# One modulated decoder layer: gated attention, convolution branch and gated feed-forward

A Trainium2 kernel in Tile, and a series of changes to it. Each change is traced through the code, then its result is given.

The kernel processes 512 tokens of width 1024 through a mixer with four attention heads and a depthwise convolution branch, and then through a gated feed-forward network. TensorE forms the products in PSUM banks. Most fp32 operands are split into a high and a low part by ScalarE and by VectorE or GpSimd, and `mm3` adds three products of these parts. Columns 16 to 47 of `mod` are sums of products of rows of `adaT` with `cb`; `ada_load` fetches these rows on the ScalarE queue and `ada_op` sums them on VectorE. Tiles come from pools whose tags have a limited number of slots, the framework orders every pair of conflicting accesses, and `in_order()` also keeps VectorE, ScalarE and GpSimd in program order through the middle of the mixer's output projection.

## The inputs

The reference program's inputs, by name, type and shape:

~~~text
x: float32 [1, 512, 1024]
c: float32 [1, 1024]
ada_w: float32 [1, 1024, 6144]
ada_b: float32 [1, 6144]
mix_pre_g: float32 [1, 1024]
mix_post_g: float32 [1, 1024]
w_in: float32 [1, 1024, 6152]
qk_conv_w: float32 [1, 4, 2048]
qk_conv_b: float32 [1, 2048]
igate_b: float32 [1, 4]
fgate_b: float32 [1, 4]
ml_norm_g: float32 [1, 1024]
cv_dw_w: float32 [1, 31, 1024]
cv_dw_b: float32 [1, 1024]
cv_ln_g: float32 [1, 1024]
cv_ln_b: float32 [1, 1024]
w_out: float32 [1, 2048, 1024]
ffn_pre_g: float32 [1, 1024]
ffn_post_g: float32 [1, 1024]
ffn_up: float32 [1, 1024, 5632]
ffn_conv_w: float32 [1, 3, 5632]
ffn_conv_b: float32 [1, 5632]
ffn_down: float32 [1, 2816, 1024]
~~~

## The kernel

This version passes the check below. Parts that the changes do not touch are left out, as marked.

~~~python
from contextlib import ExitStack, contextmanager
import numpy as np
import concourse.bass as bass
import concourse.tile as tile
from concourse import mybir
from concourse._compat import with_exitstack
from concourse.masks import make_identity
F32 = mybir.dt.float32
F32R = mybir.dt.float32r
BF16 = mybir.dt.bfloat16
AF = mybir.ActivationFunctionType
ALU = mybir.AluOpType
PSUM = bass.MemoryType.PSUM
P = 128
D = 1024
T = 512
KT = D // P
NT = T // P
H = 4
DH = 256
DFF = 2816
NF = DFF // P
CK = 31
LATER = 100000
EPS = 1e-6
SLOTS = 44
ADAS = 2
SIDE = 5
CVS = 4
WSLOTS = 20
RAWS = 2
VEC = {}
# ... lines 33 to 40 left out
NVEC = _n
MIX = [*range(6), *range(8, 12), 6, 7]
PAIRS = [(12, 13), (14, 15)]
@with_exitstack
def decoder_layer(ctx, tc, w_glu0, x, xT, c, adaT, vecs, w_glu, w_qko, w_v0, w_v, w_out, w_os, w_up, w_down, out):
    nc = tc.nc
    V, S, G, PE = nc.vector, nc.scalar, nc.gpsimd, nc.tensor
    const = ctx.enter_context(tc.tile_pool(name="const", bufs=1))
    slots = ctx.enter_context(tc.tile_pool(name="slots", bufs=SLOTS))
    wpool = ctx.enter_context(tc.tile_pool(name="wpool", bufs=WSLOTS))
    raws = ctx.enter_context(tc.tile_pool(name="raws", bufs=RAWS))
    upool = ctx.enter_context(tc.tile_pool(name="upool", bufs=1))
    dram = ctx.enter_context(tc.tile_pool(name="dram", bufs=1, space=bass.MemoryType.DRAM))
    adas = ctx.enter_context(tc.tile_pool(name="adas", bufs=ADAS))
    vpool = ctx.enter_context(tc.tile_pool(name="vpool", bufs=2))
    cvs = ctx.enter_context(tc.tile_pool(name="cvs", bufs=CVS))
    small = ctx.enter_context(tc.tile_pool(name="small", bufs=6))
    psum = ctx.enter_context(tc.tile_pool(name="psum", bufs=1, space=PSUM))
    @contextmanager
    def in_order():
        traced = nc.cur_bb.bb.instructions
        first = traced[-1]
        yield
        a = next(i for i in reversed(range(len(traced))) if traced[i] is first) + 1
        last = {}
        for ins in traced[a:]:
            if ins.engine in (V.engine, S.engine, G.engine):
                if ins.engine in last:
                    tc.add_manual_dep(ins, last[ins.engine].name, mybir.DependencyInfo(mybir.DependencyClass.NoSync, mybir.DependencyReason.DATA),
                                      reason="program order")
                last[ins.engine] = ins
    def slot(name, dt=F32):
        return slots.tile([P, T], dt, tag="t", name=name)
    def mmbank(name):
        return psum.tile([P, T], F32, tag="mm", bufs=4, name=name)
    def atbank(name):
        return psum.tile([P, T], F32, tag="at", bufs=2, name=name)
    cspool = tc.tile_pool(name="cspool", bufs=1, space=PSUM)
    cps = cspool.__enter__().tile([P, D], F32, name="cps")
    cvpool = []
    def cvbank(name):
        return cvpool[0].tile([P, T], F32, tag="cv", name=name)
    ident = const.tile([P, P], F32, name="ident")
    make_identity(nc, ident)
    ones = const.tile([P, P], F32, name="ones")
    V.memset(ones, 1.0)
    tri = const.tile([P, P], F32, name="tri")
    G.affine_select(out=tri, in_=ones, pattern=[[1, P]], compare_op=ALU.is_ge, fill=0.0, base=0, channel_multiplier=-1)
    cmask = const.tile([P, P], F32, name="cmask")
    V.memset(cmask, 0.0)
    G.affine_select(out=cmask, in_=cmask, pattern=[[1, P]], compare_op=ALU.is_ge, fill=1e30, base=0, channel_multiplier=-1)
    zero = const.tile([P, 1], F32, name="zero")
    V.memset(zero, 0.0)
    mhalf = const.tile([P, NT], F32, name="mhalf")
    V.memset(mhalf, -0.5)
    vec = const.tile([P, NVEC], F32, name="vec")
    cb = const.tile([P, D], F32, name="cb")
    crow = slots.tile([P, T], F32, tag="t", name="crow"), slots.tile([P, T], F32, tag="t", name="crow")
    for hf in range(2):
        nc.sync.dma_start(crow[hf][:1, :], c[hf * T : (hf + 1) * T].rearrange("(a n) -> a n", a=1))
    xn = [[slot(f"xn{tt}_{hf}") for hf in range(2)] for tt in range(NT)]
    for tt in range(NT):
        for hf in range(2):
            (nc.scalar if hf else nc.sync).dma_start(xn[tt][hf], x[tt * P : (tt + 1) * P, hf * T : (hf + 1) * T])
    FIRST = VEC["mix_pre_g"][1]
    def vcol(name, i):
        a = VEC[name][0] + i
        return vec[:, a : a + 1]
    def vcols(name, i, n):
        a = VEC[name][0] + i
        return vec[:, a : a + n]
    for hf in range(2):
        PE.matmul(cps[:, hf * T : (hf + 1) * T], ones[:1, :], crow[hf][:1, :], start=True, stop=True)
    first_silu = const.tile([P, 1], F32, name="first_silu")
    S.activation(first_silu, zero, AF.Silu)
    mod = const.tile([P, 48], F32, name="mod")
    spare = []
    def ada_load(i, asked=None):
        j = (i - 30) % 5
        if j < 4 and 30 <= i < 39:
            r = spare[0][:, 2 * j : 2 * j + 2, :].rearrange("p j t -> p (j t)")
        elif i == 26:
            r = vpool.tile([P, 2 * T + 8], F32, tag="vh", name=f"ada_{i}")[:, :D]
        else:
            r = adas.tile([P, D], F32, tag="ada", name=f"ada_{i}")
        d = nc.scalar.dma_start(r, adaT[i // 2][:, (i % 2) * D : (i % 2 + 1) * D])
        if asked is not None:
            tc.add_manual_dep(d.ins, asked.ins.name, mybir.DependencyInfo(mybir.DependencyClass.NoSync, mybir.DependencyReason.DATA),
                              reason="order on ScalarE")
        ada_rows[i] = r
    ada_rows = {}
    def ada_block(i, behind, asked=None):
        ada_load(i, asked)
        ada_op(i, behind)
    def ada_op(i, behind):
        r = ada_rows[i]
        junk = small.tile([P, D], BF16, tag="junk", bufs=1, name=f"junk_{i}")
        t = V.scalar_tensor_tensor(out=junk, in0=r, scalar=1.0, in1=cb, op0=ALU.mult, op1=ALU.mult, accum_out=mod[:, i : i + 1])
        tc.add_manual_dep(t.ins, behind.ins.name, mybir.DependencyInfo(mybir.DependencyClass.NoSync, mybir.DependencyReason.DATA),
                          reason="order on VectorE")
    def ada_done(a, b):
        V.tensor_tensor(out=mod[:, a:b], in0=mod[:, a:b], in1=vcols("ada_b", a, b - a), op=ALU.add)
    def w_split(src, name, pool=None, tag="w", eng=None, pin=None):
        n = src.shape[1]
        pool = pool or wpool
        hi = pool.tile([P, T], F32R, tag=tag, name=f"{name}h")
        lo = pool.tile([P, T], F32R, tag=tag, name=f"{name}l")
        S.activation(hi[:, :n], src, AF.Copy)
        op = (eng or G).tensor_tensor(out=lo[:, :n], in0=src, in1=hi[:, :n].bitcast(F32), op=ALU.subtract)
        if pin is not None:
            behind(op, pin)
        return hi, lo
    def w_load(view, name, pool=None, tag="w"):
        n = view.shape[1]
        r = raws.tile([P, 2048], F32, tag="raw", name=name)
        nc.sync.dma_start(r[:, :n], view)
        return [w_split(r[:, a : min(a + T, n)], f"{name}_{a}", pool, tag) for a in range(0, n, T)]
    def blk(pieces, b):
        hi, lo = pieces[b // 4]
        a = (b % 4) * P
        return hi[:, a : a + P], lo[:, a : a + P]
    def mm3(ps, a, b, start, stop, onto=False):
        for n, (x, y) in enumerate(((a[0], b[0]), (a[0], b[1]), (a[1], b[0]))):
            PE.matmul(ps, x, y, start=start and n == 0, stop=stop and n == 2, skip_group_check=onto)
    def colsum(acc, n, name):
        ps = atbank(name)
# ... lines 167 to 174 left out
    def rms_bcast(ps, n, scale, name, bank=atbank):
        m = n // P
        t = small.tile([P, NT], F32, tag="rt", name=f"{name}_t")
        V.tensor_scalar(out=t[:, :m], in0=ps[:, :m], scalar1=scale, scalar2=EPS, op0=ALU.mult, op1=ALU.add)
        r = small.tile([P, NT], F32, tag="rr", name=f"{name}_r")
        G.tensor_tensor(out=r[:, :m], in0=t[:, :m], in1=mhalf[:, :m], op=ALU.pow)
        return bcast(r, n, f"{name}_b", bank)
    def rms_factor(acc, n, scale, name):
        return rms_bcast(colsum(acc, n, f"{name}_s"), n, scale, name)
    RD = float(D) ** 0.5
    first = []
    def first_load(k):
        r = raws.tile([P, 2048], F32, tag="raw", name=f"ada{k}")
# ... lines 188 to 195 left out
    TURNED = KT // 2
# ... lines 197 to 205 left out
    for tt in range(NT):
        xsq = small.tile([P, 2], F32, tag="adap", name=f"xsq{tt}")
        S.activation(xjunks[0], xn[tt][0], AF.Square, accum_out=xsq[:, :1])
        V.scalar_tensor_tensor(out=xjunks[1], in0=xn[tt][1], scalar=1.0, in1=xn[tt][1], op0=ALU.mult, op1=ALU.mult, accum_out=xsq[:, 1:])
        if tt == 1:
            S.activation(cb, cps, AF.Silu)
            cspool.__exit__(None, None, None)
            cvpool.append(ctx.enter_context(tc.tile_pool(name="cvpool", bufs=2, space=PSUM)))
        if tt:
            x_turn(tt - 1, last)
        last = small.tile([P, 2], F32, tag="gsk", name=f"xs{tt}")
# ... lines 217 to 222 left out
    def ada_sum(k, i):
        if i == 0:
            part[k] = small.tile([P, 2], F32, tag="adap", name=f"adap{k}")
        junk = small.tile([P, D], BF16, tag="junk", bufs=1, name=f"junk{k}_{i}")
# ... lines 227 to 230 left out
    bp1 = const.tile([P, KT], F32, name="bp1")
    V.tensor_scalar(out=bp1, in0=vcols("ada_b", 0, 2 * KT).rearrange("p (j two) -> p j two", two=2)[:, :, 0], scalar1=1.0, scalar2=None,
                    op0=ALU.add)
    g32 = const.tile([P, KT], F32, name="g32")
# ... lines 235 to 241 left out
    def u_tiles(name):
        hi = upool.tile([P, KT, T], F32R, tag="uh", name=f"{name}h")
        lo = upool.tile([P, KT, T], F32R, tag="ul", name=f"{name}l")
        return hi, lo, [(hi[:, j, :], lo[:, j, :]) for j in range(KT)]
    _, _, u = u_tiles("u")
    def make_u(j, src, n, gs, sh, rb, hi, lo, name):
        t = slots.tile([P, T], F32, tag="t", name=f"{name}t")[:, :n]
# ... lines 249 to 254 left out
    def glu_weights(i):
        glu_w[i] = w_load(w_glu[i], f"wglu{i}")
    banks0 = [mmbank(f"glu{i}") if i < 4 else atbank(f"glu{i}") if i < 6 else cvbank(f"glu{i}") for i in range(G0)]
    def passes(wk, k, which):
        for a, b in ((0, 0), (1, 0), (0, 1)):
            for i in which:
                PE.matmul(banks0[i], blk(wk, i)[a], u[k][b], start=k == 0 and a == b, stop=False)
    for k in range(KT):
        wk = {}
        r = adas.tile([P, D], F32, tag="ada", name=f"wglu0_{k}")
# ... lines 265 to 272 left out
        gsk = small.tile([P, 2], F32, tag="gsk", name=f"gsk{k}")
# ... lines 274 to 315 left out
    def behind(op, other):
        tc.add_manual_dep(op.ins, other.ins.name, mybir.DependencyInfo(mybir.DependencyClass.NoSync, mybir.DependencyReason.DATA),
                          reason="order on VectorE")
# ... lines 319 to 324 left out
    def proj(ps, pieces, off):
        for k in range(KT):
            mm3(ps, blk(pieces, off + k), u[k], k == 0, k == KT - 1)
# ... lines 328 to 336 left out
    cvw = const.tile([P, CK * KT], F32, name="cvw")
    behind(V.tensor_scalar(out=cvw, in0=vcols("cv_dw_w", 0, CK * KT), scalar1=0.5, scalar2=None, op0=ALU.mult), last_u)
    vs = [None] * H
    SPLIT = (H - 1,)
    gz = const.tile([P, NT, 2 * H], F32, name="gz")
    GB = 2 * H
    def make_v(h):
        n = DH + (0 if h else GB)
        wv = []
        for q in range(0, KT, 4):
            r = raws.tile([P, 2048], F32, tag="raw", name=f"wv{h}_{q}")
            nc.sync.dma_start(r[:, : 4 * n], w_v[h - 1, q // 4] if h else w_v0[q // 4])
            if h:
                for i in range(2):
                    hi, lo = w_split(r[:, i * 2 * n : (i + 1) * 2 * n], f"wv{h}_{q + i}")
                    wv += [(hi[:, :n], lo[:, :n]), (hi[:, n:], lo[:, n:])]
            else:
                wv += [tuple(w[:, :n] for w in w_split(r[:, i * n : (i + 1) * n], f"wv{h}_{q + i}")) for i in range(4)]
        dt = F32R if h in SPLIT else F32
        va = vpool.tile([P, 2 * T + 8], dt, tag="vh", name=f"v{h}").rearrange("p (c n) -> p c n", c=NT)
        V.tensor_copy(va[:, :, DH:], ones[:, None, :2].to_broadcast([P, NT, 2]))
        vs[h] = [va[:, cc, :] for cc in range(NT)]
        if h in SPLIT:
            vl = [slot(f"vl{h}_{i}", F32R) for i in range(2)]
            vl = [vl[cc // 2][:, (cc % 2) * DH : (cc % 2 + 1) * DH] for cc in range(NT)]
            vs[h] = [(va[:, cc, :], vl[cc]) for cc in range(NT)]
        banks = [mmbank(f"v{h}_{tt}") for tt in range(NT)]
        for tt, ps in enumerate(banks):
            ts = slice(tt * P, (tt + 1) * P)
            for k in range(KT):
                mm3(ps[:, :n], (u[k][0][:, ts], u[k][1][:, ts]), wv[k], k == 0, k == KT - 1)
            if h == 0:
                V.tensor_tensor(out=gz[:, tt, :], in0=ps[:, DH : DH + GB], in1=vcols("gate_b", 0, GB), op=ALU.add)
            S.activation(va[:, tt, :DH], ps[:, :DH], AF.Copy)
            if h in SPLIT:
                V.tensor_tensor(out=vl[tt], in0=ps[:, :DH], in1=va[:, tt, :DH].bitcast(F32), op=ALU.subtract)
            if tt > 1:
                yield
    def pair(z, hi, lo, pin=None):
        S.activation(hi, z, AF.Copy)
        last_pair[0] = V.tensor_tensor(out=lo, in0=z, in1=hi.bitcast(F32), op=ALU.subtract)
        if pin is not None:
            behind(last_pair[0], pin)
        return hi, lo
    last_pair = [None]
    def conv4(ps, i, name):
        t = slot(f"{name}c")
# ... lines 384 to 389 left out
    ghalf = const.tile([P, KT], F32, name="ghalf")
# ... lines 391 to 393 left out
    last_conv4, last_act = [None], [None]
    taps, acts = {}, {}
    CV_BEHIND = {(1, 0): 5, (1, 3): 6, (2, 1): 7}
    def head_load(h):
# ... lines 398 to 401 left out
    def head_proj(h, i):
# ... lines 403 to 406 left out
        if i < 2:
            qs.append(conv4(ps, e, f"q{h}_{i}"))
        elif i < 4:
            ks.append(conv4(ps, 8 + e, f"k{h}_{i}"))
        else:
            t = slot(f"so{h}_{i}")
            last_act[0] = S.activation(t, ps, AF.Tanh, scale=0.5)
            so.append(t)
        taps[h, i], acts[h, i] = last_conv4[0], last_act[0]
        if (h, i) in CV_BEHIND:
            cv_block(CV_BEHIND[h, i], last_conv4[0])
    last_lo, last_hn = [None], [None]
    def attention(h):
        _, qs, ks, so = heads[h]
        two = h in SPLIT
        if two:
            halves_e = list(zip(head_tiles(f"Eh{h}", F32R), head_tiles(f"El{h}", F32R)))
        for cc in range(NT):
            n = NS[cc]
            sp = atbank(f"s{h}_{cc}")
            for d in range(2):
                if two:
                    mm3(sp[:, :n], [z[:, cc * P : (cc + 1) * P] for z in ks[d]], [z[:, cc * P :] for z in qs[d]], d == 0, d == 1)
                else:
                    PE.matmul(sp[:, :n], ks[d][:, cc * P : (cc + 1) * P], qs[d][:, cc * P :], start=d == 0, stop=d == 1)
            V.scalar_tensor_tensor(out=E[h][cc], in0=sp[:, :n], scalar=DH**-0.5, in1=E[h][cc], op0=ALU.mult, op1=ALU.mult)
            if two:
                E[h][cc] = pair(E[h][cc], *halves_e[cc])
            if cc % 2:
                yield
        ssq = small.tile([P, NT], F32, tag="ssq", name=f"ssq{h}")
        dm = small.tile([P, NT], F32, tag="dm", name=f"dm{h}")
        hn = [slot(f"hn{h}_{i}") for i in range(2)]
        for tt in range(NT):
            o = atbank(f"o{h}_{tt}")
            for cc in range(tt + 1):
                a = (tt - cc) * P
                if two:
                    (eh, el), (vh, vl) = [z[:, a : a + P] for z in E[h][cc]], vs[h][cc]
                    PE.matmul(o[:, : DH + 2], eh, vh, start=cc == 0, stop=False)
                    PE.matmul(o[:, :DH], eh, vl, start=False, stop=False)
                    PE.matmul(o[:, : DH + 2], el, vh, start=False, stop=cc == tt)
                else:
                    PE.matmul(o[:, : DH + 2], E[h][cc][:, a : a + P], vs[h][cc], start=cc == 0, stop=cc == tt)
            junk = small.tile([P, DH], BF16, tag="junk2", bufs=2, name=f"junko{h}_{tt}")
            hv = hn[tt // 2][:, (tt % 2) * DH : (tt % 2 + 1) * DH]
            S.activation(dm[:, tt : tt + 1], o[:, DH : DH + 1], AF.Abs, scale=EPS**0.5)
            S.activation(hv, o[:, :DH], AF.Copy)
            S.activation(junk, hv, AF.Square, scale=DH**-0.5, accum_out=ssq[:, tt : tt + 1])
            if tt in (1, 2):
                yield
        fac = small.tile([P, NT], F32, tag="fac", name=f"fac{h}")
        V.tensor_tensor(out=dm, in0=dm, in1=em[:, :, h], op=ALU.max)
        G.tensor_tensor(out=dm, in0=dm, in1=dm, op=ALU.mult)
        G.tensor_tensor(out=ssq, in0=ssq, in1=dm, op=ALU.add)
        G.tensor_tensor(out=fac, in0=ssq, in1=mhalf, op=ALU.pow)
        for tt in range(NT):
            hv = hn[tt // 2][:, (tt % 2) * DH : (tt % 2 + 1) * DH]
            last_hn[0] = V.tensor_scalar(out=hv, in0=hv, scalar1=fac[:, tt : tt + 1], scalar2=None, op0=ALU.mult)
        yield
        for e in range(2):
            tp = atbank(f"hT{h}_{e}")
            for tt in range(NT):
                src = hn[tt // 2][:, (tt % 2) * DH + e * P : (tt % 2) * DH + (e + 1) * P]
                PE.transpose(tp[:, tt * P : (tt + 1) * P], src, ident)
            t = so[e]
            V.scalar_tensor_tensor(out=t, in0=t, scalar=1.0, in1=tp, op0=ALU.add, op1=ALU.mult)
            hi, lo = slot(f"hh{h}_{e}", F32R), slot(f"hl{h}_{e}", F32R)
            g = ghalf[:, 2 * h + e : 2 * h + e + 1]
            S.activation(hi, t, AF.Copy, scale=g)
            last_lo[0] = V.scalar_tensor_tensor(out=lo, in0=t, scalar=g, in1=hi.bitcast(F32), op0=ALU.mult, op1=ALU.subtract)
            hy[2 * h + e] = (hi, lo)
    for _ in make_v(0):
        pass
    def g16(name):
        return const.tile([P, NT, H], F32, name=name)
# ... lines 483 to 493 left out
    OFF = [0, 512, 896, 1152]
    NS = [T - cc * P for cc in range(NT)]
    PLACE = [(0, 0), (1, 0), (2, 0), (1, 384)]
    def head_tiles(name, dt, three=None):
        three = three or [slots.tile([P, T], dt, tag="t", name=f"{name}{i}") for i in range(3)]
        return [three[s][:, a : a + n] for (s, a), n in zip(PLACE, NS)]
    E = [None] * H
    LOW = 32
    Ms = const.tile([P, T], F32R, name="Ms")
    V.memset(Ms.bitcast(F32), 0.0)
    rowsel = const.tile([P, H], F32R, name="rowsel")
    V.tensor_tensor(out=rowsel, in0=ident[:, :H], in1=ident[:, LOW : LOW + H], op=ALU.add)
    def make_E(h):
        mb = atbank(f"Mb{h}")
        PE.matmul(mb, rowsel[:, h : h + 1].to_broadcast([P, P]), Ms, start=True, stop=True)
        md = slot(f"Md{h}")
        V.tensor_tensor(out=md.rearrange("p (t m) -> p t m", t=NT), in0=mb.rearrange("p (t m) -> p t m", t=NT),
                        in1=cmask[:, None, :].to_broadcast([P, NT, P]), op=ALU.add)
        E[h] = head_tiles(f"E{h}", F32)
        for cc in range(NT):
            b = ga[:, cc, h : h + 1]
            S.activation(E[h][cc][:, :P], md[:, cc * P : (cc + 1) * P], AF.Exp, bias=b, scale=-1.0)
            if cc < NT - 1:
                S.activation(E[h][cc][:, P:], mb[:, (cc + 1) * P :], AF.Exp, bias=b, scale=-1.0)
# ... lines 518 to 547 left out
    RD = float(D) ** 0.5
    gains = const.tile([P, 4 * KT], F32, name="gains")
    rows_d = [dram.tile([D], F32, tag=f"row{i}", name=f"row_d{i}") for i in range(4)]
    def send_rows(a, n, queue=nc.scalar):
        send_turned(a, n, turn_rows(a, n, mmbank if a == KT else atbank), queue)
# ... lines 553 to 558 left out
    def send_turned(a, n, t, queue):
        for i in range(n // KT):
            queue.dma_start(rows_d[a // KT + i].rearrange("(j p) -> j p", p=P), t[i * KT : (i + 1) * KT, :])
    def row(i, make, name, queue=nc.scalar):
        rows = make(name) if make is not cvtile else [make(f"{name}r{hf}") for hf in range(2)]
        for hf, r in enumerate(rows):
            queue.dma_start(r, rows_d[i][hf * T : (hf + 1) * T].partition_broadcast(P))
        return rows
    def gain(i, first, g):
        V.scalar_tensor_tensor(out=gains[:, i * KT : (i + 1) * KT], in0=mod[:, first : first + KT], scalar=RD, in1=vcols(g, 0, KT),
                               op0=ALU.mult, op1=ALU.mult)
    x1_d = [[dram.tile([P, T], F32, tag=f"x1d{tt}_{hf}", name=f"x1d{tt}_{hf}") for hf in range(2)] for tt in range(NT)]
    def cvtile(name):
        return cvs.tile([P, T], F32, tag="cvs", name=name)
    def sq_sum(src, col, name):
        junk = small.tile([P, T], BF16, tag="junk", bufs=1, name=f"{name}junk")
        S.activation(junk, src, AF.Square, accum_out=col)
    def token_factor(sq, name):
        t = small.tile([P, 1], F32, tag="tt", name=f"{name}t")
        V.tensor_scalar(out=t, in0=sq[:, :1], scalar1=sq[:, 1:2], scalar2=D * EPS, op0=ALU.add, op1=ALU.add)
        r = small.tile([P, 1], F32, tag="tr", name=f"{name}r")
        G.tensor_tensor(out=r, in0=t, in1=mhalf[:, :1], op=ALU.pow)
        return r
    def tok(tt):
        return slice(tt * P, (tt + 1) * P)
    HT = T // 2
    KF = 12
    KA = 4
    sc2 = mod[:, 24:40].rearrange("p (j two) -> p j two", two=2)
    msq = const.tile([P, 2 * NT], F32, name="msq")
    def wo_rows(hf, a, b):
        return w_load(w_out[hf, :, a * T : b * T], f"wo{hf}_{a}")
    mixa = [mmbank(f"mixa{tt}") for tt in range(NT)]
    def mix_first(n):
        if n in (0, 4):
            wo[0] = wo_rows(0, n, n + 4)
        k = MIX[n]
        for tt, ps in enumerate(mixa):
            mm3(ps, (hy[k][0][:, tok(tt)], hy[k][1][:, tok(tt)]), wo[0][n % 4], n == 0, n == KF - 1)
    def token_sums(za, zb, name):
        sums, s4 = cvtile(f"os{name}"), cvtile(f"o4{name}")
        s1, s2 = sums[:, :HT], sums[:, HT:]
        V.tensor_tensor(out=s1, in0=za[:, HT:], in1=zb[:, HT:], op=ALU.add)
        V.tensor_tensor(out=za[:, HT:], in0=za[:, :HT], in1=za[:, HT:], op=ALU.subtract)
        V.tensor_tensor(out=s2, in0=s1, in1=za[:, :HT], op=ALU.subtract)
        V.tensor_tensor(out=s4[:, :HT], in0=zb[:, :HT], in1=s2, op=ALU.subtract)
        return {"a": za, "b": zb, "s": sums, "4": s4[:, :HT]}
    def token_part(z, kinds, name):
        at = lambda z, h: [tuple(v[:, h * HT + q * P : h * HT + (q + 1) * P] for v in z) for q in range(2)]
        out = {}
        for n in kinds:
            if n == "4":
                t = slot(f"o4{name}t", F32R)
                out["p3"] = at(pair(z[n], t[:, :HT], t[:, HT:]), 0)
            else:
                t = pair(z[n], slot(f"oh{name}{n}", F32R), slot(f"ol{name}{n}", F32R))
                for h, which in enumerate({"a": ("p1", "p7"), "b": ("p2", "p4"), "s": ("p5", "p6")}[n]):
                    out[which] = at(t, h)
        return out
    def row_part(which, m):
        b = {"p1": 1, "p2": 0, "p6": 1, "p7": 2, "p3": 3, "p4": 0}.get(which)
        z = ot1[m] if which == "p5" else wraw[m][:, b * T : (b + 1) * T]
        wf[which, m] = w_split(z, f"o{which}_{m}", eng=V)
# ... lines 622 to 625 left out
    def row_last(m):
        b21, b11 = (wraw[m][:, b * T : (b + 1) * T] for b in range(2))
        V.tensor_tensor(out=b21, in0=b21, in1=b11, op=ALU.subtract)
    def block(which, m):
        ps = {"p1": banks[2:], "p6": banks[2:], "p7": banks[2:], "p5": banks[:2], "p3": banks[:2], "p2": mixa[:2], "p4": mixa[2:]}[which]
        for q in range(2):
            mm3(ps[q], tf[m][which][q], wf[which, m], m == 0 and which in ("p1", "p5"), m == 1, True)
    ys = [None] * KT
    ysum = const.tile([P, T], F32, name="ysum")
    ysq = const.tile([P, T], F32, name="ysq")
    last_tap = [None]
    def cv_block(j, behind=None):
        tc.cur_priority += LATER
        cp = cvbank(f"cv{j}")
        w = lambda tap: cvw[:, tap * KT + j : tap * KT + j + 1]
        S.activation(cp, cvx[j], AF.Identity, bias=vcol("cv_dw_b", j), scale=w(CK - 1))
        side = None
        for d in range(1, SIDE + 1):
            t = cvs.tile([P, T], F32, tag="cvs", name=f"cs{j}_{d}")
# ... lines 645 to 651 left out
        for d in range(SIDE + 1, CK):
            last_tap[0] = V.scalar_tensor_tensor(out=cp[:, d:], in0=cvx[j][:, : T - d], scalar=w(CK - 1 - d), in1=cp[:, d:], op0=ALU.mult, op1=ALU.add)
            if behind is not None:
                tc.add_manual_dep(last_tap[0].ins, behind.ins.name, mybir.DependencyInfo(mybir.DependencyClass.NoSync, mybir.DependencyReason.DATA),
# ... lines 656 to 662 left out
        if j:
            mean_of = ys[0] if j == 1 else ysum
            dl = cvtile(f"ydl{j}")
            V.scalar_tensor_tensor(out=dl, in0=mean_of, scalar=-1.0 / j, in1=y, op0=ALU.mult, op1=ALU.add)
            dst = ysq if j == 1 else dl
# ... lines 668 to 670 left out
            G.tensor_tensor(out=ysum, in0=mean_of, in1=y, op=ALU.add)
        tc.cur_priority -= LATER
    for j in range(5):
        cv_block(j, head0_tap if j == 4 else None)
    def norm_mean():
        tot = cvbank("ytot")
        PE.matmul(tot, ones, ysum, start=True, stop=True)
        dm = cvtile("ydm")
        V.scalar_tensor_tensor(out=dm, in0=tot, scalar=-1.0 / P, in1=ysum, op0=ALU.mult, op1=ALU.add)
        S.activation(dm, dm, AF.Square, scale=KT**-0.5)
        V.tensor_tensor(out=ysq, in0=ysq, in1=dm, op=ALU.add)
        for j in range(KT):
            V.scalar_tensor_tensor(out=ys[j], in0=tot, scalar=-1.0 / D, in1=ys[j], op0=ALU.mult, op1=ALU.add)
    yr = []
    def norm_sums():
        yr.append(colsum(ysq, T, "ry_s"))
    def norm_rows():
        yb = rms_bcast(yr[0], T, 1.0 / D, "ry", cvbank)
        for j in range(KT):
            V.tensor_tensor(out=ys[j], in0=ys[j], in1=yb, op=ALU.mult)
            S.activation(ys[j], ys[j], AF.Silu, bias=vcol("cv_ln_b", j), scale=vcol("cv_ln_g", j))
            if j >= KT // 2:
                continue
            hi, lo = slot(f"yh{j}", F32R), slot(f"yl{j}", F32R)
            S.activation(hi, ys[j], AF.Copy)
            V.tensor_tensor(out=lo, in0=ys[j], in1=hi.bitcast(F32), op=ALU.subtract)
            hy[KT + j] = (hi, lo)
    for h in range(H - 1):
        head_load(h + 1)
        steps = attention(h)
        if h == 0:
            head_proj(1, 0)
        next(steps)
        head_proj(h + 1, 1 if h == 0 else 0)
        next(steps)
        if h:
            head_proj(h + 1, 1)
        head_proj(h + 1, 2)
        next(steps)
        head_proj(h + 1, 3)
        next(steps)
        head_proj(h + 1, 4)
        next(steps)
        if h + 1 in SPLIT:
            for zs in heads[h + 1][1:3]:
                zs[:] = [pair(z, slot(f"qkh{h}", F32R), slot(f"qkl{h}", F32R)) for z in zs]
        head_proj(h + 1, 5)
        make_E(h + 1)
        if h == H - 2:
            norm_mean()
            tc.cur_priority += LATER
            for i in range(16, 24):
                ada_block(i, last_tap[0])
            for i in range(24, 29):
                ada_block(i, taps[H - 1, 1 if i < 27 else 3], acts[H - 1, 0 if i < 27 else 2])
            tc.cur_priority -= LATER
        values = make_v(h + 1)
        next(values)
        for _ in steps:
            pass
        next(values)
        if h == H - 2:
            norm_sums()
    ada_done(16, 24)
    gain(0, 16, "mix_post_g")
    wo, tf, wf = {}, {}, {}
    steps = attention(H - 1)
    next(steps)
    mix_first(0)
    wraw = upool.tile([P, 2, 2048], F32, tag="uh", name="wo_raw")
    wraw = [wraw[:, m, :] for m in range(2)]
    next(steps)
    norm_rows()
    za = token_sums(ys[4], ys[5], "0")
    tf[0] = token_part(za, "asb4", "0")
    spare.append(upool.tile([P, KT, T], F32, tag="ul", name="spare"))
    for n in range(1, 5):
        mix_first(n)
    for m, r in enumerate(wraw):
        nc.sync.dma_start(r, w_os[m])
    rows0 = turn_rows(0, KT, cvbank)
    next(steps)
    mix_first(5)
    next(steps)
    mix_first(6)
    mid = wo_rows(0, 8, 10)
    ot1 = []
    for m in range(2):
        ot1.append(cvtile(f"ot1_{m}"))
        V.tensor_tensor(out=ot1[m], in0=wraw[m][:, 2 * T : 3 * T], in1=wraw[m][:, T : 2 * T], op=ALU.subtract)
    for i in range(29, 35):
        ada_block(i, last_pair[0])
    zb = token_sums(ys[6], ys[7], "1")
    with in_order():
        next(steps)
        mix_first(7)
        wo[0] = mid
        for n in range(8, 10):
            mix_first(n)
        r10 = raws.tile([P, 2048], F32, tag="raw", name="wo10")
        nc.sync.dma_start(r10[:, : 2 * T], w_out[0, :, 10 * T :])
        send_turned(0, KT, rows0, nc.sync)
        wide1 = vpool.tile([P, 2 * T + 8], F32, tag="vh", name="g1r")
        g1r = row(0, lambda n: [wide1[:, :T], wide1[:, T : 2 * T]], "g1", nc.sync)
        tf[1] = token_part(zb, "a", "1")
        for which in ("p1", "p5"):
            for m in range(2):
                row_part(which, m)
            if which == "p1":
                tf[1].update(token_part(zb, "s", "1"))
        wo[0] = [None, None] + [w_split(r10[:, n * T : (n + 1) * T], f"wo10_{n}", eng=V) for n in range(2)]
        for i in range(35, 40):
            ada_load(i)
        for _ in steps:
            pass
        banks = [atbank(f"mixb{tt}") if tt < 2 else cvbank(f"mixb{tt}") for tt in range(NT)]
        for which in ("p1", "p5"):
            for m in range(2):
                block(which, m)
        for n in range(10, KF):
            mix_first(n)
        tf[1].update(token_part(zb, "b", "1"))
        tf[1].update(token_part(zb, "4", "1"))
        op1, op5 = ([cvtile(f"{n}_{q}") for q in range(2)] for n in ("op1", "op5"))
        for m in range(2):
            row_part("p2", m)
        for q in range(2):
            S.activation(op1[q], banks[2 + q], AF.Copy)
        for m in range(2):
            block("p2", m)
        for m in range(2):
            row_sums(m)
        for q in range(2):
            S.activation(op5[q], banks[q], AF.Copy)
        for m in range(2):
            row_part("p6", m)
            block("p6", m)
        for m in range(2):
            row_last(m)
        for m in range(2):
            row_part("p4", m)
            block("p4", m)
        ada_op(35, last_lo[0])
        for m in range(2):
            row_part("p7", m)
        for m in range(2):
            row_part("p3", m)
        wo_r = raws.tile([P, 2048], F32, tag="raw", name="wo1_0")
        nc.sync.dma_start(wo_r, w_out[1, :, : 4 * T])
        ou = vpool.tile([P, 2 * T + 8], F32, tag="vh", name="ou")
        ou = [ou[:, q * T : (q + 1) * T] for q in range(2)]
        for q in range(2):
            S.activation(ou[q], banks[2 + q], AF.Copy)
        for m in range(2):
            block("p7", m)
        for q in range(2):
            V.tensor_tensor(out=banks[q], in0=banks[q], in1=ou[q], op=ALU.add)
        for m in range(2):
            block("p3", m)
        mg = [slot(f"mg{tt}") for tt in range(NT)]
        wo = [w_split(wo_r[:, n * T : (n + 1) * T], f"wo1_{n}") for n in range(2)]
        for tt in range(2):
            V.tensor_tensor(out=mixa[tt], in0=mixa[tt], in1=op1[tt], op=ALU.add)
        ada_op(36, last_lo[0])
        op7 = [cvtile(f"op7_{q}") for q in range(2)]
        for q in range(2):
            S.activation(op7[q], banks[2 + q], AF.Copy)
        for q in range(2):
            V.tensor_tensor(out=banks[2 + q], in0=banks[2 + q], in1=op5[q], op=ALU.add)
        wo += [w_split(wo_r[:, n * T : (n + 1) * T], f"wo1_{n}") for n in range(2, 4)]
        for q in range(2):
            V.tensor_tensor(out=mixa[2 + q], in0=mixa[2 + q], in1=op7[q], op=ALU.add)
        for i in range(37, 40):
            ada_op(i, last_lo[0])
        for tt in range(NT):
            V.tensor_tensor(out=mg[tt], in0=mixa[tt], in1=g1r[0], op=ALU.mult)
            sq_sum(mixa[tt], msq[:, 2 * tt : 2 * tt + 1], f"mixa{tt}")
    ada_done(24, 40)
    for n_, k in enumerate(MIX[:KA]):
        for tt, ps in enumerate(banks):
            mm3(ps, (hy[k][0][:, tok(tt)], hy[k][1][:, tok(tt)]), wo[n_], False, False, True)
    V.scalar_tensor_tensor(out=gains[:, KT : 2 * KT], in0=sc2[:, :, 0], scalar=1.0, in1=vcols("ffn_pre_g", 0, KT), op0=ALU.add, op1=ALU.mult)
    V.tensor_scalar(out=gains[:, KT : 2 * KT], in0=gains[:, KT : 2 * KT], scalar1=RD, scalar2=None, op0=ALU.mult)
    V.tensor_copy(gains[:, 2 * KT : 3 * KT], sc2[:, :, 1])
    wo = [w for a in range(KA, KF, 4) for w in wo_rows(1, a, a + 4)]
    x1 = [[slot(f"x1_{tt}_{hf}") for hf in range(2)] for tt in range(NT)]
    for tt in range(NT):
        for hf in range(2):
            nc.sync.dma_start(x1[tt][hf], x[tok(tt), hf * T : (hf + 1) * T])
    u2h = upool.tile([P, 2, KT, HT], F32R, tag="uh", name="u2h")
    u2l = upool.tile([P, 2, KT, HT], F32R, tag="ul", name="u2l")
    uns = {}
    def chain_sums(tt):
        ps = banks[tt]
        sq_sum(ps, msq[:, 2 * tt + 1 : 2 * tt + 2], f"mixb{tt}")
        un = adas.tile([P, D], F32, tag="ada", name=f"un{tt}")
        uns[tt] = [un[:, :T], un[:, T:]]
        V.tensor_tensor(out=uns[tt][1], in0=ps, in1=g1r[1], op=ALU.mult)
        return token_factor(msq[:, 2 * tt : 2 * tt + 2], f"rm{tt}")
    def chain_x(tt, r):
        xsq = small.tile([P, 2], F32, tag="xsq", name=f"xsq{tt}")
        for hf, m in enumerate((mg[tt], uns[tt][1])):
            V.scalar_tensor_tensor(out=x1[tt][hf], in0=m, scalar=r, in1=x1[tt][hf], op0=ALU.mult, op1=ALU.add)
            sq_sum(x1[tt][hf], xsq[:, hf : hf + 1], f"x1_{tt}_{hf}")
        for hf, un in enumerate(uns[tt]):
            V.tensor_tensor(out=un, in0=x1[tt][hf], in1=gs2r[hf], op=ALU.mult)
        return token_factor(xsq, f"rf{tt}")
    def chain_u(tt, r):
        for hf, un in enumerate(uns[tt]):
            V.scalar_tensor_tensor(out=un, in0=un, scalar=r, in1=sh2r[hf], op0=ALU.mult, op1=ALU.add)
    turned = {}
    def turn_tile(tt):
        turned[tt] = [atbank(f"xT{tt}_{hf}") for hf in range(2)]
        for tp, un in zip(turned[tt], uns[tt]):
            for i in range(NT):
                PE.transpose(tp[:, i * P : (i + 1) * P], un[:, i * P : (i + 1) * P], ident)
    def turn_out(tt):
        for hf, tp in enumerate(turned[tt]):
# ... lines 889 to 891 left out
            S.activation(hi, part, AF.Copy)
            last_lo[0] = V.tensor_tensor(out=lo, in0=part, in1=hi.bitcast(F32), op=ALU.subtract)
    def mix_last(tt, a, b):
        for n_, k in enumerate(MIX[KA:KF]):
            if a <= n_ < b:
                mm3(banks[tt], (hy[k][0][:, tok(tt)], hy[k][1][:, tok(tt)]), wo[n_], False, n_ == KF - KA - 1, True)
    def raw_up(i):
        r = raws.tile([P, 2048], F32, tag="raw", name=f"wup{i}")
# ... lines 900 to 902 left out
    def up_split(i, r, pool, tag):
        q = len(up_w[i])
        up_w[i].append(w_split(r[:, q * T : (q + 1) * T], f"wup{i}_{q * T}", pool, tag, V))
    NE = 3
# ... lines 907 to 915 left out
    send_rows(KT, 2 * KT, nc.sync)
    gs2r = row(1, cvtile, "gs2", nc.sync)
    sh2r = row(2, cvtile, "sh2", nc.sync)
    raw2 = raw_up(2)
    early += [[mmbank(f"up{i}_{half}") for half in range(2)] for i in range(2)]
# ... lines 921 to 963 left out
    def halves(z):
        return z.rearrange("p (h t) -> p h t", h=2)
    def conv3(ps, i, name):
        t = cvtile(f"{name}c")
        w = lambda tap: vcol("ffn_conv_w", tap * 44 + i)
        S.activation(t, ps, AF.Identity, bias=vcol("ffn_conv_b", i), scale=w(2))
# ... lines 970 to 972 left out
    NM = NF // 2
    g2_d = [dram.tile([P, 3 * HT], F32, tag=f"g2d{m}", name=f"g2d{m}") for m in range(NM)]
    t2_d = [dram.tile([P, T], F32, tag=f"t2d{m}", name=f"t2d{m}") for m in range(NM)]
    pairs = []
    turn, held = [], [False]
    def behind_turn(op):
        if held[0]:
            tc.add_manual_dep(op.ins, turn[-1].ins.name, mybir.DependencyInfo(mybir.DependencyClass.NoSync, mybir.DependencyReason.DATA),
                              reason="order on VectorE")
    def split(src, hi, lo):
        S.activation(hi, src, AF.Copy)
        behind_turn(V.tensor_tensor(out=lo, in0=src, in1=hi.bitcast(F32), op=ALU.subtract))
# ... lines 985 to 1000 left out
    for i in range(NF):
        if i < NE:
            pa, pg = early[i]
        else:
            pieces = w_load(w_up[i], f"wup{i}")
            if i in (4, 8, 12, 16):
                ada_block(38 + i // 2, last_lo[0])
                ada_block(39 + i // 2, last_lo[0])
            if i == 19:
                ada_done(40, 48)
                gain(3, 40, "ffn_post_g")
                send_rows(3 * KT, KT)
                wide = adas.tile([P, D], F32, tag="ada", name="g2r")
# ... lines 1014 to 1024 left out
        if i % 2 == 0:
            F = vpool.tile([P, 2 * T + 8], F32, tag="vh", name=f"F{i // 2}")
# ... lines 1027 to 1031 left out
    fsq = const.tile([P, 2 * NT], F32, name="fsq")
# ... lines 1033 to 1036 left out
    more = upool.tile([P, 2, 2048], F32, tag="uh", name="wdmore")
    kept = upool.tile([P, 5, 3 * HT], F32, tag="ul", name="g2kept")
    def wd_raw(m, n):
        return raws.tile([P, 2048], F32, tag="raw", name=f"wd{n}_{m}") if m % 4 < 2 else more[:, m % 2, :]
    def parts(r, names):
        out = {}
        for name, b in names:
            hi, lo = wpool.tile([P, T], F32R, tag="w", name=f"{name}h"), wpool.tile([P, T], F32R, tag="w", name=f"{name}l")
# ... lines 1045 to 1047 left out
    def quarter(r, b):
        return r[:, b * T : (b + 1) * T]
    loaded = {}
    def load1(m):
        loaded[m] = r = wd_raw(m, 1)
        nc.sync.dma_start(r[:, T:], w_down[m][:, T:])
# ... lines 1054 to 1071 left out
    def load_g2(m):
        nc.sync.dma_start(kept[:, m % 5, :], g2_d[m])
# ... lines 1074 to 1079 left out
    def part(form, q):
        return tuple(z[:, q * P : (q + 1) * P] for z in form)
    def halves_of(pair):
        return [tuple(z[:, h * HT : (h + 1) * HT] for z in pair) for h in range(2)]
# ... lines 1084 to 1105 left out
    for which in ("p1", "p5", "p6", "p7"):
        for m in range(M1, NM):
            prod1(m, which)
        if which == "p1":
            sp1 = [slot(f"sp1_{q}") for q in range(2)]
            for q in range(2):
                S.activation(sp1[q], p1[q], AF.Copy)
        elif which == "p5":
            sp5 = [slot(f"sp5_{q}") for q in range(2)]
            for q in range(2):
                S.activation(sp5[q], p5[q], AF.Copy)
        elif which == "p6":
            su = [slot(f"su_{q}") for q in range(2)]
            for q in range(2):
# ... lines 1120 to 1127 left out
    def prod2(m, which, q):
# ... lines 1129 to 1131 left out
        for i, (x, y) in enumerate(((a[0], b[0]), (a[0], b[1]), (a[1], b[0]))):
            PE.matmul(ps[q], x, y, start=False, stop=m == NM - 1 and i == 2, skip_group_check=True)
    for q in range(2):
        sq_sum(sp5[q], fsq[:, 2 * (2 + q) + 1 : 2 * (2 + q) + 2], f"c22_{q}")
# ... lines 1136 to 1138 left out
    for m in range(NM):
# ... lines 1140 to 1144 left out
        if M2 - NT <= m < M2:
            tt = m - M2 + NT
            xrs.append([cvtile(f"xr{tt}_{hf}") if tt < 2 else slot(f"xr{tt}_{hf}") for hf in range(2)])
            for hf in range(2):
                nc.sync.dma_start(xrs[tt][hf], x1_d[tt][hf])
# ... lines 1150 to 1166 left out
    def last_square(tt, hf):
        sq_sum(last(tt, hf), fsq[:, 2 * tt + hf : 2 * tt + hf + 1], f"dn{tt}_{hf}")
# ... lines 1169 to 1172 left out
    def last_factor(tt):
        return token_factor(fsq[:, 2 * tt : 2 * tt + 2], f"ro{tt}")
# ... lines 1175 to 1207 left out
def _layout(i):
# ... lines 1209 to 1211 left out
    def cols(w, n0):
        return w[:, n0 : n0 + P].reshape(-1, P, P).transpose(1, 0, 2)
# ... lines 1214 to 1216 left out
    vec = lambda v: v.reshape(-1, P).T
    taps = lambda w: np.concatenate([vec(r) for r in w], 1)
    gate_b = np.concatenate([f("igate_b")[0], f("fgate_b")[0]])
    ada_order = [b * KT + j for j in range(KT) for b in (1, 0)] + [2 * KT + j for j in range(KT)]
    ada_order += [b * KT + j for j in range(KT) for b in (4, 3)] + [5 * KT + j for j in range(KT)]
    adaT = f("ada_w")[0].T.reshape(48, P, D)[ada_order]
    vecs = {
        "ada_b": vec(f("ada_b")[0])[:, ada_order],
        "gate_b": np.broadcast_to(np.tile(gate_b, NT), (P, NT * 2 * H)),
        "qk_conv_w": taps(f("qk_conv_w")[0]), "cv_dw_w": taps(f("cv_dw_w")[0]), "ffn_conv_w": taps(f("ffn_conv_w")[0]),
    }
    vw = lambda w: c_(w.reshape(2, 4, P, -1).transpose(0, 2, 1, 3).reshape(2, P, -1))
# ... lines 1229 to 1250 left out
def kernel(**inputs):
# ... lines 1252 to 1255 left out
    for name, a in _layout(inputs).items():
        arrays[f"in_{name}"] = a
        args.append(nc.dram_tensor(f"in_{name}", a.shape, mybir.dt.from_np(a.dtype), kind="ExternalInput").ap())
    out = nc.dram_tensor("out", (T, D), F32, kind="ExternalOutput").ap()
# ... lines 1260 to 1266 left out
~~~

## The check

Each version is built for the chip and then run in the instruction-level simulator with its race detector on. The run must end, and the outputs must be finite and agree with the reference within bounds. A version can fail by a data race (a PSUM bank conflict among them), a semaphore race, a deadlock, NaN or inf, wrong values, a read of memory that it has not written, or a refusal by the build. The simulator fills memory that was never written with NaN and refuses most reads of bytes that still belong to an earlier tile. Tile gives a tile its slot at its first write; tiles of one tag take their slots in the order in which the code first writes them, while other ready work may be reordered; a deadlock over slots is found when the kernel is built.

## Change 1, to the kernel above

~~~diff
--- before.py
+++ after.py
@@ -116,10 +116,10 @@
     mod = const.tile([P, 48], F32, name="mod")
     spare = []
     def ada_load(i, asked=None):
-        j = (i - 30) % 5
-        if j < 4 and 30 <= i < 39:
+        j = (i - 30) % 6
+        if j < 4 and 30 <= i < 40:
             r = spare[0][:, 2 * j : 2 * j + 2, :].rearrange("p j t -> p (j t)")
-        elif i == 26:
+        elif i in (26, 29):
             r = vpool.tile([P, 2 * T + 8], F32, tag="vh", name=f"ada_{i}")[:, :D]
         else:
             r = adas.tile([P, D], F32, tag="ada", name=f"ada_{i}")
~~~

The change remaps the rows that `ada_load` fetches: row 29 goes to a `vh` tile, rows 34 and 35 to `adas`, and rows 30 to 33 and 36 to 39 to the four parts of `spare`. Two things are to be checked: whether each part of `spare` is rewritten only after `ada_op` has read its earlier row, and whether `ada_29` and `g1r` each find a free `vh` slot.

With `j = (i - 30) % 6`, rows 30 to 33 take parts 0 to 3 of `spare[0]`, rows 34 and 35 get `j` of 4 and 5 and go to `adas`, and rows 36 to 39 take parts 0 to 3 again. Rows 30 to 33 are read by `ada_op` inside `for i in range(29, 35)`. Rows 36 to 39 are fetched by `for i in range(35, 40)`, further down, so the framework makes each of these DMAs wait for the earlier read of the same bytes. In `adas`, which has two slots, rows 34 and 35 follow rows 27 and 28, whose reads are printed earlier.

Tag `vh` has two slots, and its tiles are first written in the order `v2`, `ada_26`, `v3`, `ada_29`, `g1r`. While `v3` serves `attention(H - 1)`, the other slot is free after the products with `v2` and `ada_op(26, ...)`. `ada_29` takes it and `ada_op(29, ...)` frees it. The last products with `v3` are traced before `wide1` is written, so `g1r` waits only for earlier instructions.

Verdict: it passes the check.

Result: the version passed the check.

## Change 2, on top of change 1

~~~diff
--- before.py
+++ after.py
@@ -758,8 +758,8 @@
     for m in range(2):
         ot1.append(cvtile(f"ot1_{m}"))
         V.tensor_tensor(out=ot1[m], in0=wraw[m][:, 2 * T : 3 * T], in1=wraw[m][:, T : 2 * T], op=ALU.subtract)
-    for i in range(29, 35):
-        ada_block(i, last_pair[0])
+    for i in range(30, 36):
+        ada_block(i, last_pair[0], None if i < 34 else acts[H - 1, 5])
     zb = token_sums(ys[6], ys[7], "1")
     with in_order():
         next(steps)
@@ -779,7 +779,7 @@
             if which == "p1":
                 tf[1].update(token_part(zb, "s", "1"))
         wo[0] = [None, None] + [w_split(r10[:, n * T : (n + 1) * T], f"wo10_{n}", eng=V) for n in range(2)]
-        for i in range(35, 40):
+        for i in range(36, 40):
             ada_load(i)
         for _ in steps:
             pass
@@ -789,9 +789,8 @@
                 block(which, m)
         for n in range(10, KF):
             mix_first(n)
+        op1, op5 = ([cvtile(f"{n}_{q}") for q in range(2)] for n in ("op1", "op5"))
         tf[1].update(token_part(zb, "b", "1"))
-        tf[1].update(token_part(zb, "4", "1"))
-        op1, op5 = ([cvtile(f"{n}_{q}") for q in range(2)] for n in ("op1", "op5"))
         for m in range(2):
             row_part("p2", m)
         for q in range(2):
@@ -810,11 +809,13 @@
         for m in range(2):
             row_part("p4", m)
             block("p4", m)
-        ada_op(35, last_lo[0])
+        ada_op(36, last_lo[0])
         for m in range(2):
             row_part("p7", m)
+        tf[1].update(token_part(zb, "4", "1"))
         for m in range(2):
             row_part("p3", m)
+        ada_op(37, last_lo[0])
         wo_r = raws.tile([P, 2048], F32, tag="raw", name="wo1_0")
         nc.sync.dma_start(wo_r, w_out[1, :, : 4 * T])
         ou = vpool.tile([P, 2 * T + 8], F32, tag="vh", name="ou")
@@ -831,7 +832,6 @@
         wo = [w_split(wo_r[:, n * T : (n + 1) * T], f"wo1_{n}") for n in range(2)]
         for tt in range(2):
             V.tensor_tensor(out=mixa[tt], in0=mixa[tt], in1=op1[tt], op=ALU.add)
-        ada_op(36, last_lo[0])
         op7 = [cvtile(f"op7_{q}") for q in range(2)]
         for q in range(2):
             S.activation(op7[q], banks[2 + q], AF.Copy)
@@ -840,7 +840,7 @@
         wo += [w_split(wo_r[:, n * T : (n + 1) * T], f"wo1_{n}") for n in range(2, 4)]
         for q in range(2):
             V.tensor_tensor(out=mixa[2 + q], in0=mixa[2 + q], in1=op7[q], op=ALU.add)
-        for i in range(37, 40):
+        for i in range(38, 40):
             ada_op(i, last_lo[0])
         for tt in range(NT):
             V.tensor_tensor(out=mg[tt], in0=mixa[tt], in1=g1r[0], op=ALU.mult)
~~~

The change starts the block loop at row 30 and ends it at 35, moves later `ada_op` calls, and delays `token_part(zb, "4", "1")` until after the `p7` row parts. Two things are to be checked: whether every column of `mod[:, 24:40]` is written before `ada_done(24, 40)`, and whether `op1` and `op5` find four free `cvs` slots while `o41` is still to be read.

The earlier run `range(24, 29)` writes columns 24 to 28, the new block loop writes 30 to 35, and the later calls write 36 to 39. The call that wrote column 29 is gone, yet `ada_done(24, 40)` reads it. That fault would show in simulation; a slot deadlock is found when the kernel is built, so it comes first.

Tag `cvs` has four slots. `token_sums` puts `zb["4"]` into `o41`, which is held until `token_part(zb, "4", "1")` reads it, now below the copies into `op5`. Slots go out at first write, so `op1_0`, `op1_1`, `op5_0` and `o41` fill all four, and the copy into `op5_1` has none.

`in_order()` places the ScalarE copy that reads `o41` behind that stuck copy. The additions that free `op1` and `op5_0` follow on VectorE behind the subtraction that needs that copy's `hi`, so no slot returns. The splits of `wo1_0` are stuck on ScalarE too, and those of `wo1_4` follow them in tag `w`. Both `raw` slots stay held, and `wo1_8` waits as well.

Verdict: it deadlocks.

Result: the version deadlocked.

~~~text
DeadlockException: Deadlock detected!
Tile wo1_8_3949 (needed by I-3950, InstDMACopy from kernel.py::156) is waiting for a slot of tag 'raw' of pool 'raws' (bufs=2); all of that tag's slots are held by wo1_0_3802, wo1_4_3931.
Tile op5_1_3704 (needed by I-3736, InstActivation from kernel.py::803) is waiting for a slot of tag 'cvs' of pool 'cvs' (bufs=4); all of that tag's slots are held by o41_3520, op1_0_3701, op1_1_3702, op5_0_3703.
If the tiles on a line above must be live at the same time, raise bufs= for their tag or give some of them another tag.
  line 1260, in kernel: with tile.TileContext(nc, schedule_with_timeline_sim=True) as tc:
~~~

## Change 3, to the kernel above

~~~diff
--- before.py
+++ after.py
@@ -815,6 +815,8 @@
             row_part("p7", m)
         for m in range(2):
             row_part("p3", m)
+        for i in range(36, 38):
+            ada_op(i, last_lo[0])
         wo_r = raws.tile([P, 2048], F32, tag="raw", name="wo1_0")
         nc.sync.dma_start(wo_r, w_out[1, :, : 4 * T])
         ou = vpool.tile([P, 2 * T + 8], F32, tag="vh", name="ou")
@@ -831,7 +833,6 @@
         wo = [w_split(wo_r[:, n * T : (n + 1) * T], f"wo1_{n}") for n in range(2)]
         for tt in range(2):
             V.tensor_tensor(out=mixa[tt], in0=mixa[tt], in1=op1[tt], op=ALU.add)
-        ada_op(36, last_lo[0])
         op7 = [cvtile(f"op7_{q}") for q in range(2)]
         for q in range(2):
             S.activation(op7[q], banks[2 + q], AF.Copy)
@@ -840,7 +841,7 @@
         wo += [w_split(wo_r[:, n * T : (n + 1) * T], f"wo1_{n}") for n in range(2, 4)]
         for q in range(2):
             V.tensor_tensor(out=mixa[2 + q], in0=mixa[2 + q], in1=op7[q], op=ALU.add)
-        for i in range(37, 40):
+        for i in range(38, 40):
             ada_op(i, last_lo[0])
         for tt in range(NT):
             V.tensor_tensor(out=mg[tt], in0=mixa[tt], in1=g1r[0], op=ALU.mult)
~~~

The change moves `ada_op(36, ...)` and `ada_op(37, ...)` up to just after the `p3` row parts, ahead of the `wo1_0` load, and starts the later loop at 38. Two things are to be checked: whether columns 36 to 39 of `mod` are all written before `ada_done(24, 40)`, and whether the loads of rows 36 and 37 into `spare` depend on nothing behind the moved operations.

The new loop `for i in range(36, 38)` calls `ada_op` for rows 36 and 37, and the later loop `range(38, 40)` calls it for rows 38 and 39. Each of the four columns therefore still has one writer, inside the `with in_order()` block. `ada_done(24, 40)` stands after that block and reads the columns in place, so the framework orders it behind all four writes. The calls for rows 24 to 35 are untouched.

In this mapping 36 gives `j = 1` and 37 gives `j = 2`. Those parts of `spare` held rows 31 and 32, which the block loop `range(29, 35)` reads before `in_order()` begins. The loads are issued by `for i in range(35, 40): ada_load(i)`, above the `p3` row parts, and wait for these reads and for ScalarE instructions printed before them. The moved VectorE operations wait for the loads and for `last_lo[0]`, which attention sets earlier. The single `junk` slot passes from row 35 to 36 to 37 in code order. Every wait points backwards, so no circle forms.

Verdict: it passes the check.

Result: the version passed the check.

## Change 4, to the kernel above

This one passes the check and is taken as given; later changes start from it.

~~~diff
--- before.py
+++ after.py
@@ -731,7 +731,13 @@
         next(values)
         if h == H - 2:
             norm_sums()
+    tc.cur_priority += LATER
+    for i in range(16, 24):
+        ada_block(i, last_tap[0])
     ada_done(16, 24)
+    for i in range(24, 30):
+        ada_block(i, taps[H - 1, 1 if i < 27 else 3], acts[H - 1, 0 if i < 27 else 2])
+    tc.cur_priority -= LATER
     gain(0, 16, "mix_post_g")
     wo, tf, wf = {}, {}, {}
     steps = attention(H - 1)
~~~

## Change 5, on top of change 4

~~~diff
--- before.py
+++ after.py
@@ -718,12 +718,6 @@
         make_E(h + 1)
         if h == H - 2:
             norm_mean()
-            tc.cur_priority += LATER
-            for i in range(16, 24):
-                ada_block(i, last_tap[0])
-            for i in range(24, 29):
-                ada_block(i, taps[H - 1, 1 if i < 27 else 3], acts[H - 1, 0 if i < 27 else 2])
-            tc.cur_priority -= LATER
         values = make_v(h + 1)
         next(values)
         for _ in steps:
~~~

The change removes the `ada_block` calls for rows 16 to 28 after `norm_mean()`, leaving those that follow the head loop. Two things are to be checked: whether the remaining calls write all of `mod[:, 16:24]` before `ada_done(16, 24)` and `gain(0, 16, ...)` read it, and whether `ada_26`, now first written after `v3`, finds a `vh` slot that some earlier tile releases.

After the head loop, `for i in range(16, 24)` calls `ada_block` eight times, and each call writes one column of `mod[:, 16:24]`. The next line is `ada_done(16, 24)`, and `gain(0, 16, "mix_post_g")` follows further down. Both read these columns, so the framework holds them behind the eight writes; the raised `tc.cur_priority` changes preference and removes no dependency. Their anchors, `last_tap[0]` and the `taps` and `acts` entries for head `H - 1`, come from blocks and projections traced before this point. `range(24, 30)` and the later calls cover columns 24 to 39.

Tag `vh` has two slots, now first written in the order `v1`, `v2`, `v3`, `ada_26`, `g1r`. `v3` takes the slot of `v1`, whose reads end with `attention(1)`. The products with `v2` belong to `attention(2)`, which `for _ in steps: pass` finishes inside the loop, so its slot passes to `ada_26`. `attention(H - 1)` holds `v3` and reads nothing from `ada_26`, and `ada_op(26, ...)` frees its slot for `g1r`.

Verdict: it passes the check.

Result: the version passed the check.
